# Layer mixing gated linear attention, convolution, spatial gating, then a ReLU-squared feed-forward

A Trainium2 kernel in Tile, and a series of changes to it. Each change is traced through the code, then its result is given.

The kernel takes 17 token tiles of 128 rows through four stages that hand results on through DRAM tiles such as `hT_d`, `mix_d` and `x1_d`. The first stage normalises and projects each tile and forms two-way chunked linear-attention products; the second, walking `order`, adds the gated convolution, the spatial gating and the attention output. A `Conv` gives its taps and norms as a generator, so `run(pending, n)` spreads them between the matmuls of later tiles and, through the first GA iterations, into the third stage, which applies `w_out`. The fourth stage runs the feed-forward in two groups, GA and GB, with `split` and `mm3` forming each product from three F32R matmuls. Semaphores come from the tracked tile accesses, and tags such as `raw`, `xp`, `cacc`, `y`, `z` and `g` share a fixed number of slots whose reuse is ordered by the last access of the earlier tile.

## The inputs

The reference program's inputs, by name, type and shape:

~~~text
x_prompt: float32 [1, 128, 1024]
x_sample: float32 [1, 2048, 1024]
c: float32 [1, 1024]
state_gla: float32 [1, 1, 2, 4, 64, 128]
c_ctx: float32 [1024]
w_mod: float32 [1, 1024, 6144]
b_mod: float32 [1, 6144]
norm1_g: float32 [1, 1024]
w_in: float32 [1, 1024, 2592]
w_a_gate: float32 [1, 2, 16, 256]
b_a_gate: float32 [1, 2, 256]
a_norm_g: float32 [1, 128]
w_dw: float32 [1, 31, 1, 256]
b_ln_g: float32 [1, 256]
b_ln_b: float32 [1, 256]
c_ln_g: float32 [1, 256]
c_ln_b: float32 [1, 256]
w_s: float32 [1, 4, 128, 128]
b_s: float32 [1, 4, 128]
w_out: float32 [1, 1024, 1024]
norm2_g: float32 [1, 1024]
w_ff1: float32 [1, 1024, 4096]
w_ff2: float32 [1, 4096, 1024]
final_g: float32 [1024]
~~~

## The kernel

This version passes the check below.

~~~python
import itertools
from contextlib import ExitStack
import concourse.bass as bass
import concourse.tile as tile
from concourse import mybir
from concourse.masks import make_identity
from concourse._compat import with_exitstack
F32 = mybir.dt.float32
F32R = mybir.dt.float32r
U32 = mybir.dt.uint32
AF = mybir.ActivationFunctionType
ALU = mybir.AluOpType
AX = mybir.AxisListType
PSUM = bass.MemoryType.PSUM
DRAM = bass.MemoryType.DRAM
P = 128
D = 1024
KD = D // P
NT = 17
NTOK = NT * P
H = 4
DK = 64
DV = 128
CH = 64
W_CONV = 31
PAD = W_CONV // 2
ROW = 64
DFF = 4096
EPS = 1e-6
C_LR = 1536
C_GLU = 1568
C_UV = 2080
GELU_A = 1.0 / 0.044715
GELU_S = 0.7978845608028654 * 0.044715
@with_exitstack
def tile_hybrid(
    ctx: ExitStack,
    tc: tile.TileContext,
    x_prompt, x_sample, c, state_gla, c_ctx, w_mod, b_mod, norm1_g, w_in,
    w_a_gate, b_a_gate, a_norm_g, w_dw, b_ln_g, b_ln_b, c_ln_g, c_ln_b,
    w_s, b_s, w_out, norm2_g, w_ff1, w_ff2, final_g,
    y_prompt, y_sample, new_state,
):
    nc = tc.nc
    V, S, G, T = nc.vector, nc.scalar, nc.gpsimd, nc.tensor
    ld = nc.sync
    st = nc.gpsimd
    def x_rows(t):
        return x_prompt[0] if t == 0 else x_sample[0, (t - 1) * P:t * P, :]
    def y_rows(t):
        return y_prompt[0] if t == 0 else y_sample[0, (t - 1) * P:t * P, :]
    def act(out, in_, func, scale=1.0, bias=0.0, **kw):
        S.activation(out=out, in_=in_, func=func, scale=scale, bias=bias, **kw)
    def stt(out, in0, scalar, in1, op0, op1):
        V.scalar_tensor_tensor(out=out, in0=in0, scalar=scalar, in1=in1, op0=op0, op1=op1)
    dram = ctx.enter_context(tc.tile_pool(name="dram", bufs=1, space=DRAM))
    hT_d = [dram.tile([P, 2, KD, P], F32R, name=f"hT_d{t}") for t in range(NT)]
    qd_d = [dram.tile([P, 512], F32, name=f"qd_d{t}") for t in range(NT)]
    oi_d = [dram.tile([P, 512], F32, name=f"oi_d{t}") for t in range(NT)]
    ss_d = [dram.tile([P, 512], F32, name=f"ss_d{n}") for n in range(2 * NT)]
    mix_d = [dram.tile([P, KD, P], F32, name=f"mix_d{t}") for t in range(NT)]
    x1_d = [dram.tile([P, D], F32, name=f"x1_d{t}") for t in range(NT)]
    mod_d = dram.tile([2, 4096], F32, name="mod_d")
    h2_d = [dram.tile([P, 2, KD, P], F32R, name=f"h2_d{t}") for t in range(NT)]
    const = ctx.enter_context(tc.tile_pool(name="const", bufs=1))
    ident = const.tile([P, P], F32, name="ident")
    make_identity(nc, ident)
    dec = const.tile([P, NT, H, 2], F32, name="dec")
    mhalf = const.tile([P, H], F32, name="mhalf")
    V.memset(mhalf, -0.5)
    rawp = ctx.enter_context(tc.tile_pool(name="rawp", bufs=1))
    psp = ctx.enter_context(tc.tile_pool(name="psp", bufs=4, space=PSUM))
    def raw():
        return rawp.tile([P, D], F32, tag="raw", name="raw", bufs=3)
    def xp_tile():
        return rawp.tile([P, 1536], F32, tag="xp", name="xp", bufs=3)
    def cacc():
        return rawp.tile([P, D], F32, tag="cacc", name="cacc", bufs=1)
    def zbank():
        return psp.tile([P, 512], F32, tag="z", name="z", bufs=4)
    def gbank():
        return psp.tile([P, 512], F32, tag="g", name="g", bufs=4)
    def rstd_of(out, ss, n, eps=EPS):
        V.tensor_scalar(out, ss, 1.0 / n, eps, op0=ALU.mult, op1=ALU.add)
        G.tensor_tensor(out=out, in0=out, in1=mhalf[:, 0:out.shape[-1]], op=ALU.pow)
    def gelu2(out, ps, tmp):
        act(tmp, ps, AF.Square)
        stt(tmp, tmp, GELU_A, ps, ALU.add, ALU.mult)
        act(tmp, tmp, AF.Tanh, scale=GELU_S)
        stt(out, tmp, 1.0, ps, ALU.add, ALU.mult)
    def fm_cols(pool, vec, n, name):
        t_ = pool.tile([P, n], F32, name=name)
        ld.dma_start(out=t_, in_=vec.rearrange("(k p) -> p k", p=P), allow_slow_non_contiguous=True)
        return t_
    def split(hi, lo, src):
        S.copy(out=hi, in_=src)
        V.tensor_tensor(out=lo, in0=src, in1=hi.bitcast(F32), op=ALU.subtract)
    def mm3(ps, lh, ll, rh, rl, first, last):
        T.matmul(ps, lh, rh, start=first, stop=False)
        T.matmul(ps, lh, rl, start=False, stop=False)
        T.matmul(ps, ll, rh, start=False, stop=last)
    with ExitStack() as p1:
        wp = p1.enter_context(tc.tile_pool(name="wp1", bufs=1))
        cp = p1.enter_context(tc.tile_pool(name="cp1", bufs=1))
        sb = p1.enter_context(tc.tile_pool(name="sb1", bufs=2))
        cs = cp.tile([16, P], F32, name="cs")
        ld.dma_start(out=cs[0:8], in_=c_ctx.rearrange("(k p) -> k p", p=P))
        ld.dma_start(out=cs[8:16], in_=c[0].rearrange("(k p) -> k p", p=P))
        sg0 = cp.tile([16, P], F32, name="sg0")
        first = S.activation(out=sg0, in_=cs, func=AF.Tanh, scale=0.5)
        with tc.issue_after(first.ins):
            S.preload_act_table_set("natural_log_exp_and_others")
        V.tensor_scalar(sg0, sg0, 0.5, 0.5, op0=ALU.mult, op1=ALU.add)
        V.tensor_tensor(out=sg0, in0=sg0, in1=cs, op=ALU.mult)
        pc = gbank()
        T.transpose(pc[:, 0:16], sg0, ident[0:16, 0:16])
        sc = cp.tile([P, 2, KD], F32, name="sc")
        V.tensor_copy(out=sc.rearrange("p c k -> p (c k)"), in_=pc[:, 0:16])
        def prep_load(t):
            xt = xp_tile()[:, 0:D]
            ld.dma_start(out=xt, in_=x_rows(t))
            xn = xp_tile()[:, 0:D]
            ssq = sb.tile([P, 1], F32, name="ssq", bufs=4)
            act(xn, xt, AF.Square, accum_out=ssq)
            rstd_of(ssq, ssq, D)
            V.tensor_scalar(xn, xt, ssq, None, op0=ALU.mult)
            return xn
        xn0 = prep_load(0)
        bm = cp.tile([2, 2 * D], F32, name="bm")
        ld.dma_start(out=bm, in_=b_mod[0:1, 0:2 * D].broadcast_to([2, 2 * D]))
        g1 = fm_cols(cp, norm1_g[0], KD, "g1")
        pm = [zbank() for _ in range(4)]
        for k in range(KD):
            for hf_ in range(2):
                wm = raw()
                ld.dma_start(out=wm, in_=w_mod[0, k * P:(k + 1) * P, hf_ * D:(hf_ + 1) * D])
                for q in range(2):
                    T.matmul(pm[2 * hf_ + q][0:2, :], sc[:, :, k], wm[:, q * 512:(q + 1) * 512],
                             start=k == 0, stop=k == KD - 1)
        for q in range(4):
            V.tensor_tensor(out=bm[:, q * 512:(q + 1) * 512], in0=pm[q][0:2, :], in1=bm[:, q * 512:(q + 1) * 512],
                            op=ALU.add)
        pc = gbank()
        for o in range(16):
            T.transpose(pc[:, 2 * o:2 * o + 2], bm[:, o * P:(o + 1) * P], ident[0:2, 0:2])
        sh1 = cp.tile([P, 2, KD], F32, name="sh1")
        s1 = cp.tile([P, 2, KD], F32, name="s1")
        pcv = pc[:, 0:32].rearrange("p (a k c) -> p a c k", a=2, c=2)
        V.tensor_copy(out=sh1, in_=pcv[:, 0])
        for cd in range(2):
            stt(s1[:, cd, :], pcv[:, 1, cd, :], 1.0, g1, ALU.add, ALU.mult)
        wh, wl = [], []
        rlr = cp.tile([P, KD, 32], F32, name="rlr")
        ld.dma_start(out=rlr, in_=w_in[0, :, C_LR:C_LR + 32].rearrange("(k p) n -> p k n", p=P))
        for k in range(KD):
            rw = raw()
            ld.dma_start(out=rw, in_=w_in[0, k * P:(k + 1) * P, 0:D])
            a_h = wp.tile([P, 1056], F32R, name=f"wh{k}")
            a_l = wp.tile([P, 1056], F32R, name=f"wl{k}")
            split(a_h[:, 0:768], a_l[:, 0:768], rw[:, 0:768])
            split(a_h[:, 784:1040], a_l[:, 784:1040], rw[:, 768:1024])
            for i, o in ((0, 768), (1, 1040)):
                split(a_h[:, o:o + 16], a_l[:, o:o + 16], rlr[:, k, i * 16:(i + 1) * 16])
            wh.append(a_h)
            wl.append(a_l)
        wg = cp.tile([P, H, 2, DK], F32R, name="wg")
        wgf = sb.tile([P, H, 2, DK], F32, name="la")
        V.memset(wgf, 0.0)
        for base in (0, 32, 64):
            for z in range(2):
                ld.dma_start(out=wgf[base + 16 * z:base + 16 * (z + 1), :, z, :],
                             in_=w_a_gate[0, z].rearrange("r (h k) -> r h k", h=H))
        for z in range(2):
            ld.dma_start(out=wgf[96:97, :, z, :], in_=b_a_gate[0, z:z + 1].rearrange("o (h k) -> o h k", h=H))
            ld.dma_start(out=wgf[97:98, :, z, :], in_=b_a_gate[0, z:z + 1].rearrange("o (h k) -> o h k", h=H))
        wgh = sb.tile([P, H, 2, DK], F32R, name="la")
        S.copy(out=wgh, in_=wgf)
        V.tensor_tensor(out=wg, in0=wgf, in1=wgh.bitcast(F32), op=ALU.subtract)
        S.copy(out=wg[0:64], in_=wgh[0:64].bitcast(F32))
        S.copy(out=wg[96:97], in_=wgh[96:97].bitcast(F32))
        tri = [cp.tile([P, P], F32, name=f"tri{z}") for z in range(2)]
        msk = [cp.tile([P, H, CH], F32, name=f"msk{z}") for z in range(2)]
        for z in range(2):
            G.memset(tri[z], 1.0 / 16.0)
            sgn = 1 if z == 0 else -1
            G.affine_select(out=tri[z], in_=tri[z], pattern=[[sgn, P]], compare_op=ALU.is_ge,
                            fill=0.0, base=0, channel_multiplier=-sgn)
            G.memset(tri[z][0:64, 64:128], 0.0)
            G.memset(tri[z][64:128, 0:64], 0.0)
            for h in range(H):
                V.tensor_copy(out=msk[z][0:64, h, :], in_=tri[z][0:64, 0:64])
                V.tensor_copy(out=msk[z][64:128, h, :], in_=tri[z][64:128, 64:128])
        NB = 2
        lrT = [cp.tile([P, P], F32R, name=f"lrT{i}") for i in range(NB)]
        atm = [[cp.tile([P, H, CH], F32, name=f"atm{z}{i}") for i in range(NB)] for z in range(2)]
        abd = [cp.tile([P, H, P], F32, name=f"abd{i}") for i in range(NB)]
        for i in range(NB):
            V.memset(lrT[i][96:98, :].bitcast(F32), 1.0)
            for z in range(2):
                G.memset(atm[z][i], 0.0)
            G.memset(abd[i], 0.0)
        oneh = cp.tile([P, 2, 2], F32, name="oneh")
        V.memset(oneh, 0.0)
        V.memset(oneh[:, 0, 0:1], 1.0)
        V.memset(oneh[:, 1, 1:2], 1.0)
        macc = [None]
        def mod_half(b, half):
            c0 = 2 * D + b * 512
            if half == 0:
                macc[0] = cacc().rearrange("p (c n) -> p c n", c=2)
            acc = macc[0]
            for kq in range(2):
                k0 = half * 4 + kq * 2
                wm = raw().rearrange("p (k n) -> p k n", k=2)
                ld.dma_start(out=wm, in_=w_mod[0, k0 * P:(k0 + 2) * P, c0:c0 + 512]
                             .rearrange("(k p) n -> p k n", p=P))
                for kk in range(2):
                    k = k0 + kk
                    for cd in range(2):
                        if k == 0:
                            V.tensor_scalar(acc[:, cd, :], wm[:, kk, :], sc[:, cd, k:k + 1], None, op0=ALU.mult)
                        else:
                            stt(acc[:, cd, :], wm[:, kk, :], sc[:, cd, k:k + 1], acc[:, cd, :], ALU.mult, ALU.add)
            if half == 1:
                pr = gbank()
                for cd in range(2):
                    T.matmul(pr[0:2, :], oneh[:, cd, :], acc[:, cd, :], start=cd == 0, stop=cd == 1)
                br = sb.tile([2, 512], F32, name="br", bufs=1)
                ld.dma_start(out=br, in_=b_mod[0:1, c0:c0 + 512].broadcast_to([2, 512]))
                V.tensor_tensor(out=br, in0=pr[0:2, :], in1=br, op=ALU.add)
                st.dma_start(out=mod_d[:, b * 512:(b + 1) * 512], in_=br)
        def new_ss():
            return sb.tile([P, 512], F32, name="ss", bufs=4)
        s_cur = new_ss()
        V.memset(s_cur[0:64, :], 0.0)
        s_prev = None
        ctx_b = None
        def prep(t, xn):
            cd = 0 if t == 0 else 1
            hf = sb.tile([P, KD, P], F32, name="hf", bufs=1)
            hT = sb.tile([P, 2, KD, P], F32R, name="hT", bufs=3)
            for kh in range(2):
                pt = gbank()
                for kk in range(4):
                    k = kh * 4 + kk
                    T.transpose(pt[:, kk * P:(kk + 1) * P], xn[:, k * P:(k + 1) * P], ident)
                for kk in range(4):
                    k = kh * 4 + kk
                    act(hf[:, k, :], pt[:, kk * P:(kk + 1) * P], AF.Identity, scale=s1[:, cd, k:k + 1],
                        bias=sh1[:, cd, k:k + 1])
                ks = slice(kh * 4, kh * 4 + 4)
                split(hT[:, 0, ks], hT[:, 1, ks], hf[:, ks])
            st.dma_start(out=hT_d[t], in_=hT)
            return hT
        hT_next = prep(0, xn0)
        for t in range(NT):
            hT = hT_next
            if t + 1 < NT:
                hT_next = prep(t + 1, prep_load(t + 1))
            i = t % NB
            pz = zbank()
            for k in range(KD):
                mm3(pz, hT[:, 0, k], hT[:, 1, k], wh[k][:, 0:512], wl[k][:, 0:512], k == 0, k == KD - 1)
            qk = sb.tile([P, 2, H, 2, DK], F32, name="qk", bufs=1)
            for a in range(2):
                src = pz[:, a * 256:(a + 1) * 256].rearrange("p (h k) -> p h k", h=H).unsqueeze(2) \
                    .broadcast_to([P, H, 2, DK])
                if a == 0:
                    S.mul(qk[:, 0], src, DK ** -0.5)
                else:
                    S.copy(out=qk[:, 1], in_=src)
            plr = [zbank() for _ in range(2)]
            for half in range(2):
                w0 = 512 + half * 272
                for k in range(KD):
                    mm3(plr[half][:, 0:272], hT[:, 0, k], hT[:, 1, k], wh[k][:, w0:w0 + 272], wl[k][:, w0:w0 + 272],
                        k == 0, k == KD - 1)
            lr = sb.tile([P, 32], F32, name="lr")
            v_sb = sb.tile([P, 512], F32, name="v_sb", bufs=2)
            for half in range(2):
                V.tensor_copy(out=lr[:, half * 16:(half + 1) * 16], in_=plr[half][:, 256:272])
                S.copy(out=v_sb[:, half * 256:(half + 1) * 256], in_=plr[half][:, 0:256])
            pt = gbank()
            T.transpose(pt[0:32, 0:P], lr, ident)
            lt = lrT[i]
            S.copy(out=lt[0:32, :], in_=pt[0:32, 0:P])
            V.tensor_tensor(out=lt[32:64, :], in0=pt[0:32, 0:P], in1=lt[0:32, :].bitcast(F32), op=ALU.subtract)
            S.copy(out=lt[64:96, :], in_=lt[0:32, :].bitcast(F32))
            pl = gbank()
            T.matmul(pl, lt[0:98, :], wg[0:98].rearrange("p h z k -> p (h z k)"), start=True, stop=True)
            la = sb.tile([P, H, 2, DK], F32, name="la")
            laf = la.rearrange("p h z k -> p (h z k)")
            act(laf, pl, AF.Abs)
            act(laf, laf, AF.Exp, scale=-1.0)
            act(laf, laf, AF.Ln, bias=1.0)
            stt(laf, pl, 0.0, laf, ALU.min, ALU.subtract)
            pb = gbank()
            pbv = pb.rearrange("p (h t) -> p h t", h=H)
            for h in range(H):
                for z in range(2):
                    T.matmul(pbv[z * 64:(z + 1) * 64, h, :], la[:, h, z, :], tri[z], start=True, stop=True)
            qd = sb.tile([P, H, P], F32, name="qd", bufs=2)
            kd = sb.tile([P, H, P], F32, name="kd", bufs=2)
            ke = sb.tile([P, H, P], F32, name="ke", bufs=1)
            bl = sb.tile([P, H, 2], F32, name="bl")
            pbc = pb.rearrange("p (h c t) -> p h c t", h=H, c=2)
            V.tensor_copy(out=bl[0:64], in_=pbc[0:64, :, :, CH - 1])
            V.tensor_copy(out=bl[64:128], in_=pbc[64:128, :, :, 0])
            act(kd, pbv, AF.Exp, scale=-1.0)
            act(qd, pbv, AF.Exp)
            V.tensor_tensor(out=ke.rearrange("p h (c t) -> p (h c) t", c=2),
                            in0=bl.rearrange("p h c -> p (h c)").unsqueeze(2).broadcast_to([P, 8, CH]),
                            in1=pb.rearrange("p (a t) -> p a t", a=8), op=ALU.subtract)
            act(dec[:, t], bl, AF.Exp)
            act(ke, ke, AF.Exp)
            pq = [gbank().rearrange("p (h t) -> p h t", h=H) for _ in range(2)]
            for a in (1, 0):
                for h in range(H):
                    T.transpose(pq[a][:, h, :], qk[:, a, h].rearrange("p z k -> p (z k)"), ident)
            V.tensor_tensor(out=kd, in0=kd, in1=pq[1], op=ALU.mult)
            V.tensor_tensor(out=qd, in0=qd, in1=pq[0], op=ALU.mult)
            V.tensor_tensor(out=ke, in0=ke, in1=pq[1], op=ALU.mult)
            st.dma_start(out=qd_d[t], in_=qd.rearrange("p h t -> p (h t)"))
            for z in range(2):
                pa = gbank().rearrange("p (h t) -> p h t", t=CH)
                zz = slice(z * 64, (z + 1) * 64)
                for h in range(H):
                    for cc in range(2):
                        cs_ = slice(cc * CH, (cc + 1) * CH)
                        T.matmul(pa[cs_, h, :], kd[zz, h, cs_], qd[zz, h, cs_], start=True, stop=True)
                V.copy_predicated(atm[z][i], msk[z].bitcast(U32), pa[:, 0:H, :])
            for cc in range(2):
                cs_ = slice(cc * CH, (cc + 1) * CH)
                G.tensor_tensor(out=abd[i][cs_, :, cs_], in0=atm[0][i][cs_], in1=atm[1][i][cs_], op=ALU.add)
            pk = gbank()
            for h in range(H):
                T.transpose(pk[:, h * P:(h + 1) * P], ke[:, h, :], ident)
            kT = sb.tile([P, 512], F32, name="kT", bufs=1)
            S.copy(out=kT, in_=pk)
            for cc in range(2):
                cs_ = slice(cc * CH, (cc + 1) * CH)
                pd = gbank()
                for h in range(H):
                    hs = slice(h * P, (h + 1) * P)
                    T.matmul(pd[:, hs], kT[cs_, hs], v_sb[cs_, hs], start=True, stop=True)
                n = 2 * t + cc
                nxt = new_ss()
                for h in range(H):
                    hs = slice(h * P, (h + 1) * P)
                    stt(nxt[0:64, hs], s_cur[0:64, hs], dec[0:64, t, h, cc:cc + 1], pd[0:64, hs], ALU.mult, ALU.add)
                if n == 0:
                    ctx_b = sb.tile([P, 512], F32, name="ctxb", bufs=1)
                    S.copy(out=ctx_b[64:128, :], in_=pd[64:128, :])
                elif n != 2:
                    S.copy(out=s_prev[64:128, :], in_=pd[64:128, :])
                    st.dma_start(out=ss_d[n - 1], in_=s_prev)
                if n == 1:
                    for h in range(H):
                        hs = slice(h * P, (h + 1) * P)
                        stt(ctx_b[64:128, hs], s_prev[64:128, hs], dec[64:128, 0, h, 0:1], ctx_b[64:128, hs],
                            ALU.mult, ALU.add)
                    st.dma_start(out=new_state[0, 0, 1].rearrange("h k v -> k h v"),
                                 in_=ctx_b[64:128, :].rearrange("k (h v) -> k h v", h=H))
                    st.dma_start(out=new_state[0, 0, 0].rearrange("h k v -> k h v"),
                                 in_=nxt[0:64, :].rearrange("k (h v) -> k h v", h=H))
                    V.memset(s_cur[64:128, :], 0.0)
                    st.dma_start(out=ss_d[1], in_=s_cur)
                    s_cur = new_ss()
                    ld.dma_start(out=s_cur[0:64, :].rearrange("k (h v) -> k h v", h=H),
                                 in_=state_gla[0, 0, 0].rearrange("h k v -> k h v"))
                elif n == 2 * NT - 1:
                    ld.dma_start(out=s_cur[64:128, :].rearrange("k (h v) -> k h v", h=H),
                                 in_=state_gla[0, 0, 1].rearrange("h k v -> k h v"))
                    st.dma_start(out=ss_d[n], in_=s_cur)
                else:
                    s_prev = s_cur
                    s_cur = nxt
            po = gbank()
            for h in range(H):
                T.matmul(po[:, h * DV:(h + 1) * DV], abd[i][:, h, :], v_sb[:, h * DV:(h + 1) * DV],
                         start=True, stop=True)
            oi = sb.tile([P, 512], F32, name="oi", bufs=1)
            S.copy(out=oi, in_=po)
            st.dma_start(out=oi_d[t], in_=oi)
            if t >= 1:
                mod_half((t - 1) // 2, (t - 1) % 2)
    with ExitStack() as p2:
        wa = p2.enter_context(tc.tile_pool(name="wp2a", bufs=1))
        wb = p2.enter_context(tc.tile_pool(name="wp2b", bufs=1))
        cp = p2.enter_context(tc.tile_pool(name="cp2", bufs=1))
        sb = p2.enter_context(tc.tile_pool(name="sb2", bufs=2))
        wh, wl, gh, gl = [], [], [], []
        for k in range(KD):
            rw = raw()
            ld.dma_start(out=rw, in_=w_in[0, k * P:(k + 1) * P, C_GLU:C_GLU + D])
            a_h = wa.tile([P, D], F32R, name=f"wh2{k}")
            a_l = wa.tile([P, D], F32R, name=f"wl2{k}")
            split(a_h, a_l, rw)
            wh.append(a_h)
            wl.append(a_l)
        for k in range(0, KD, 2):
            rw = raw().rearrange("p (k n) -> p k n", k=2)
            ld.dma_start(out=rw, in_=w_in[0, k * P:(k + 2) * P, D:D + 512].rearrange("(k p) n -> p k n", p=P))
            a_h = wb.tile([P, 2, 512], F32R, name=f"gh{k}")
            a_l = wb.tile([P, 2, 512], F32R, name=f"gl{k}")
            split(a_h, a_l, rw)
            gh += [a_h[:, 0], a_h[:, 1]]
            gl += [a_l[:, 0], a_l[:, 1]]
        ang = fm_cols(cp, a_norm_g[0], 1, "ang")
        blg = fm_cols(const, b_ln_g[0], 2, "blg")
        blb = fm_cols(const, b_ln_b[0], 2, "blb")
        clg = fm_cols(cp, c_ln_g[0], 2, "clg")
        for v_ in (ang, blg, blb, clg):
            V.tensor_scalar(v_, v_, 0.5, None, op0=ALU.mult)
        wdr = cp.tile([W_CONV, 256], F32, name="wdr")
        ld.dma_start(out=wdr, in_=w_dw[0, :, 0, :])
        wd = const.tile([P, 2, W_CONV], F32, name="wd")
        for ct in range(2):
            pt = gbank()
            T.transpose(pt[:, 0:W_CONV], wdr[:, ct * P:(ct + 1) * P], ident[0:W_CONV, 0:W_CONV])
            V.tensor_scalar(wd[:, ct, :], pt[:, 0:W_CONV], 0.5, None, op0=ALU.mult)
        wsr = sb.tile([P, H, P], F32, name="sg")
        ld.dma_start(out=wsr, in_=w_s[0].rearrange("h p q -> p h q"))
        wsT = cp.tile([P, H, P], F32, name="wsT")
        pt = gbank()
        for h in range(H):
            T.transpose(pt[:, h * P:(h + 1) * P], wsr[:, h, :], ident)
        V.tensor_copy(out=wsT.rearrange("p h q -> p (h q)"), in_=pt)
        cbr = sb.tile([P, 256], F32, name="cbr", bufs=1)
        ld.dma_start(out=cbr, in_=c_ln_b[0:1, :].broadcast_to([P, 256]))
        bsr = cp.tile([1, H, P], F32, name="bsr")
        ld.dma_start(out=bsr, in_=b_s[0:1])
        one1 = cp.tile([1, 64], F32, name="one1")
        V.memset(one1, 1.0)
        tcn = cp.tile([P, 2, P], F32, name="tcn")
        pt = gbank()
        for h in range(H):
            o_ = pt[(h % 2) * 64:(h % 2 + 1) * 64, (h // 2) * P:(h // 2 + 1) * P]
            T.matmul(o_, cbr[:, h * 64:(h + 1) * 64], wsT[:, h, :], start=True, stop=False)
            T.matmul(o_, one1, bsr[:, h, :], start=False, stop=True)
        V.tensor_scalar(tcn.rearrange("p a b -> p (a b)"), pt[:, 0:256], 0.5, None, op0=ALU.mult)
        def normalize(out, in_, eps):
            bst = const.tile([P, 6], F32, name="bst", bufs=2)
            V.bn_stats(bst, in_)
            mv = const.tile([P, 3], F32, name="mv", bufs=2)
            V.bn_aggr(mv[:, 0:2], bst)
            rstd_of(mv[:, 1:2], mv[:, 1:2], 1, eps)
            stt(mv[:, 2:3], mv[:, 0:1], -1.0, mv[:, 1:2], ALU.mult, ALU.mult)
            act(out, in_, AF.Identity, scale=mv[:, 1:2], bias=mv[:, 2:3])
        class Conv:
            def __init__(self, tiles):
                self.tiles = tiles
                self.rw = P if tiles[0] == 0 else ROW
                self.nr = len(tiles) * P // self.rw
                n = 2 * self.nr * (self.rw + 2 * PAD)
                self.xp = xp_tile()[:, 0:n].rearrange("p (c r w) -> p c r w", c=2, r=self.nr)
                for ct in range(2):
                    G.memset(self.xp[:, ct, :, 0:PAD], 0.0)
                    G.memset(self.xp[:, ct, :, PAD + self.rw:], 0.0)
            def put(self, t, src):
                r = self.tiles.index(t) * P // self.rw
                n = P // self.rw
                for ct in range(2):
                    S.copy(out=self.xp[:, ct, r:r + n, PAD:PAD + self.rw],
                           in_=src[:, ct * P:(ct + 1) * P].rearrange("p (r w) -> p r w", r=n))
            def steps(self):
                nt = len(self.tiles) * P
                self.acc = cacc().rearrange("p (c n) -> p c n", c=2)
                def tap(ct, w):
                    o_ = self.acc[:, ct, 0:nt].rearrange("p (r w) -> p r w", r=self.nr)
                    i_ = self.xp[:, ct, :, w:w + self.rw]
                    if w == 0:
                        V.tensor_scalar(o_, i_, wd[:, ct, 0:1], None, op0=ALU.mult)
                    else:
                        stt(o_, i_, wd[:, ct, w:w + 1], o_, ALU.mult, ALU.add)
                def norm(j):
                    t = self.tiles[j]
                    js = slice(j * P, (j + 1) * P)
                    pc = gbank()
                    for ct in range(2):
                        T.transpose(pc[:, ct * P:(ct + 1) * P], self.acc[:, ct, js], ident)
                    tmp = raw()
                    yb = tmp[:, 0:256]
                    normalize(yb, pc[:, 0:256], EPS)
                    pc = gbank()
                    for ct in range(2):
                        T.transpose(pc[:, ct * P:(ct + 1) * P], yb[:, ct * P:(ct + 1) * P], ident)
                    ob = tmp[:, 256:512].rearrange("p (c n) -> p c n", c=2)
                    th = tmp[:, 512:768].rearrange("p (c n) -> p c n", c=2)
                    for ct in range(2):
                        p_ = pc[:, ct * P:(ct + 1) * P]
                        act(th[:, ct, :], p_, AF.Tanh, scale=blg[:, ct:ct + 1], bias=blb[:, ct:ct + 1])
                        act(ob[:, ct, :], p_, AF.Identity, scale=blg[:, ct:ct + 1], bias=blb[:, ct:ct + 1])
                    stt(ob, th, 1.0, ob, ALU.add, ALU.mult)
                    st.dma_start(out=mix_d[t][:, 4:6, :], in_=ob)
                for w in range(W_CONV):
                    for ct in range(2):
                        yield lambda ct=ct, w=w: tap(ct, w)
                for j in range(len(self.tiles)):
                    yield lambda j=j: norm(j)
        def run(steps, n):
            for _ in range(n):
                f = next(steps, None)
                if f is None:
                    return
                f()
        cgroups = [[0], [13, 14, 15, 16], [9, 10, 11, 12], [5, 6, 7, 8], [3, 4], [1, 2]]
        order = [0] + list(range(NT - 1, 0, -1))
        conv = None
        pending = iter(())
        r_next = None
        for t in order:
            hT = sb.tile([P, 2, KD, P], F32R, name="hT2", bufs=3)
            st.dma_start(out=hT, in_=hT_d[t])
            if conv is None or t not in conv.tiles:
                conv = Conv([g for g in cgroups if t in g][0])
            pz = zbank()
            for k in range(KD):
                mm3(pz, hT[:, 0, k], hT[:, 1, k], wh[k][:, 0:512], wl[k][:, 0:512], k == 0, k == KD - 1)
            ag = sb.tile([P, 256], F32, name="ag")
            act(ag, pz[:, 256:512], AF.Tanh, scale=0.5)
            stt(ag, ag, 1.0, pz[:, 0:256], ALU.add, ALU.mult)
            pt = gbank()
            for ct in range(2):
                T.transpose(pt[:, ct * P:(ct + 1) * P], ag[:, ct * P:(ct + 1) * P], ident)
            conv.put(t, pt)
            run(pending, 6)
            pz = zbank()
            for k in range(KD):
                mm3(pz, hT[:, 0, k], hT[:, 1, k], wh[k][:, 512:1024], wl[k][:, 512:1024], k == 0, k == KD - 1)
            uv = sb.tile([P, 512], F32, name="uv")
            gelu2(uv, pz, uv)
            normalize(uv[:, 256:512], uv[:, 256:512], 4 * EPS)
            pg = gbank()
            for h in range(H):
                T.matmul(pg[(h % 2) * 64:(h % 2 + 1) * 64, (h // 2) * P:(h // 2 + 1) * P],
                         uv[:, 256 + h * 64:256 + (h + 1) * 64], wsT[:, h, :], start=True, stop=True)
            pu = gbank()
            for ct in range(2):
                T.transpose(pu[:, ct * P:(ct + 1) * P], uv[:, ct * P:(ct + 1) * P], ident)
            oc = sb.tile([P, 2, P], F32, name="oc")
            for ct in range(2):
                stt(oc[:, ct, :], pg[:, ct * P:(ct + 1) * P], clg[:, ct:ct + 1], tcn[:, ct, :], ALU.mult, ALU.add)
            V.tensor_tensor(out=oc, in0=oc, in1=pu[:, 0:256].rearrange("p (c n) -> p c n", c=2), op=ALU.mult)
            st.dma_start(out=mix_d[t][:, 6:8, :], in_=oc)
            run(pending, 6)
            pz = zbank()
            for k in range(KD):
                mm3(pz, hT[:, 0, k], hT[:, 1, k], gh[k], gl[k], k == 0, k == KD - 1)
            sg = sb.tile([P, 512], F32, name="sg")
            act(sg, pz, AF.Tanh, scale=0.5)
            stt(sg, sg, 1.0, pz, ALU.add, ALU.mult)
            qd = sb.tile([P, H, P], F32, name="qd2")
            ld.dma_start(out=qd.rearrange("p h t -> p (h t)"), in_=qd_d[t])
            oi = sb.tile([P, 512], F32, name="oi2")
            ld.dma_start(out=oi, in_=oi_d[t])
            po = gbank()
            for cc in (1, 0):
                n = 2 * t + cc
                r = sb.tile([P, 512], F32, name="r", bufs=4)
                ld.dma_start(out=r, in_=ss_d[n])
                if t > 0:
                    if r_next is not None:
                        tn, cn = (n + 1) // 2, (n + 1) % 2
                        for h in range(H):
                            hs = slice(h * P, (h + 1) * P)
                            stt(r[64:128, hs], r_next[64:128, hs], dec[64:128, tn, h, cn:cn + 1], r[64:128, hs],
                                ALU.mult, ALU.add)
                    r_next = r
                cs_ = slice(cc * CH, (cc + 1) * CH)
                for h in range(H):
                    hs = slice(h * P, (h + 1) * P)
                    T.matmul(po[cs_, hs], qd[:, h, cs_], r[:, hs], start=True, stop=True)
            V.tensor_tensor(out=oi, in0=oi, in1=po, op=ALU.add)
            osq = sb.tile([P, 512], F32, name="osq", bufs=1)
            s4 = sb.tile([P, H], F32, name="s4")
            for h in range(H):
                hs = slice(h * P, (h + 1) * P)
                act(osq[:, hs], oi[:, hs], AF.Square, accum_out=s4[:, h:h + 1])
            rstd_of(s4, s4, DV)
            for h in range(H):
                hs = slice(h * P, (h + 1) * P)
                S.mul(osq[:, hs], oi[:, hs], s4[:, h:h + 1])
            V.tensor_tensor(out=oi, in0=osq, in1=sg, op=ALU.mult)
            pt = gbank()
            for h in range(H):
                T.transpose(pt[:, h * P:(h + 1) * P], oi[:, h * P:(h + 1) * P], ident)
            oa = sb.tile([P, 512], F32, name="oa", bufs=1)
            S.mul(oa, pt, ang[:, 0:1])
            st.dma_start(out=mix_d[t][:, 0:4, :], in_=oa.rearrange("p (h t) -> p h t", h=H))
            run(pending, 6)
            if t == conv.tiles[0]:
                pending = itertools.chain(pending, conv.steps())
    GA, GB = list(range(16, 7, -1)), list(range(7, -1, -1))
    BLK = 3 * P
    NF = DFF // P
    CF = 2
    WB = 14
    wp = ctx.enter_context(tc.tile_pool(name="wp3", bufs=1))
    hp = ctx.enter_context(tc.tile_pool(name="hp", bufs=1))
    yp = ctx.enter_context(tc.tile_pool(name="yp", bufs=1))
    def wtile():
        return wp.tile([P, D], F32R, tag="w", name="w", bufs=WB)
    def ytile(dt=F32):
        return yp.tile([P, D], dt, tag="y", name="y", bufs=9)
    def xtile(dt=F32):
        return sb.tile([P, D], dt, tag="ex", name="ex", bufs=2)
    def h2_block():
        return [hp.tile([P, KD, BLK], F32R, tag=f"h2{a}", name=f"h2{a}", bufs=3) for a in range(2)]
    def g2row(dst, cd):
        ld.dma_start(out=dst, in_=mod_d[cd:cd + 1, 3 * D:4 * D].broadcast_to([P, D]))
    h2 = {}
    with ExitStack() as p3:
        sb = p3.enter_context(tc.tile_pool(name="sb3", bufs=2))
        wh, wl = [], []
        for k in range(KD):
            rw = raw()
            ld.dma_start(out=rw, in_=w_out[0, k * P:(k + 1) * P, :])
            a_h = wtile()
            a_l = wtile() if k < KD - 2 else ytile(F32R)
            split(a_h, a_l, rw)
            wh.append(a_h)
            wl.append(a_l)
        g1r = ytile()
        ld.dma_start(out=g1r, in_=mod_d[1:2, 0:D].broadcast_to([P, D]))
        g2 = fm_cols(sb, norm2_g[0], KD, "g2")
        sh2 = sb.tile([P, 2, KD], F32, name="sh2", bufs=1)
        s2 = sb.tile([P, 2, KD], F32, name="s2", bufs=1)
        for cd in range(2):
            ld.dma_start(out=sh2[:, cd, :], in_=mod_d[cd, D:2 * D].rearrange("(k p) -> p k", p=P),
                         allow_slow_non_contiguous=True)
            ld.dma_start(out=s2[:, cd, :], in_=mod_d[cd, 2 * D:3 * D].rearrange("(k p) -> p k", p=P),
                         allow_slow_non_contiguous=True)
            stt(s2[:, cd, :], s2[:, cd, :], 1.0, g2, ALU.add, ALU.mult)
        for grp in (GA, GB):
            for j, t in enumerate(grp):
                cd = 0 if t == 0 else 1
                if t == 0:
                    g1r = ytile()
                    ld.dma_start(out=g1r, in_=mod_d[0:1, 0:D].broadcast_to([P, D]))
                if grp is GA and j < 8:
                    run(pending, 20 if j < 7 else 1000)
                mt = ytile()
                ld.dma_start(out=mt, in_=mix_d[t].rearrange("p k t -> p (k t)"))
                mh, ml = xtile(F32R), xtile(F32R)
                split(mh, ml, mt)
                x1 = ytile()
                ld.dma_start(out=x1, in_=x_rows(t))
                tmp = ytile()
                for half in range(2):
                    fs = slice(half * 512, (half + 1) * 512)
                    pz = zbank()
                    for k in range(KD):
                        ks = slice(k * P, (k + 1) * P)
                        mm3(pz, mh[:, ks], ml[:, ks], wh[k][:, fs], wl[k][:, fs], k == 0, k == KD - 1)
                    V.tensor_tensor(out=tmp[:, fs], in0=pz, in1=g1r[:, fs], op=ALU.mult)
                    V.tensor_tensor(out=x1[:, fs], in0=tmp[:, fs], in1=x1[:, fs], op=ALU.add)
                st.dma_start(out=x1_d[t], in_=x1)
                ssq = sb.tile([P, 1], F32, name="ssq3", bufs=2)
                act(tmp, x1, AF.Square, accum_out=ssq)
                rstd_of(ssq, ssq, D)
                V.tensor_scalar(tmp, x1, ssq, None, op0=ALU.mult)
                hf = tmp.rearrange("p (k t) -> p k t", k=KD)
                for kq in range(2):
                    pt = gbank()
                    for kk in range(4):
                        k = kq * 4 + kk
                        T.transpose(pt[:, kk * P:(kk + 1) * P], tmp[:, k * P:(k + 1) * P], ident)
                    for kk in range(4):
                        k = kq * 4 + kk
                        act(hf[:, k, :], pt[:, kk * P:(kk + 1) * P], AF.Identity, scale=s2[:, cd, k:k + 1],
                            bias=sh2[:, cd, k:k + 1])
                if grp is GA:
                    if j % 3 == 0:
                        h2[0, j // 3] = h2_block()
                    b_ = h2[0, j // 3]
                    js = slice(j % 3 * P, (j % 3 + 1) * P)
                    split(b_[0][:, :, js], b_[1][:, :, js], hf)
                else:
                    hs2 = [raw().bitcast(F32R).rearrange("p (k t) -> p k t", k=KD) for _ in range(2)]
                    split(hs2[0], hs2[1], hf)
                    for a in range(2):
                        st.dma_start(out=h2_d[t][:, a], in_=hs2[a])
    sb = ctx.enter_context(tc.tile_pool(name="sb4", bufs=2))
    def epilogue(t, y):
        cd = 0 if t == 0 else 1
        if rows["cd"] != cd:
            rows["g2"] = cacc()
            g2row(rows["g2"], cd)
            rows["cd"] = cd
        x1 = raw()
        ld.dma_start(out=x1, in_=x1_d[t])
        V.tensor_tensor(out=y, in0=y, in1=rows["g2"], op=ALU.mult)
        V.tensor_tensor(out=x1, in0=x1, in1=y, op=ALU.add)
        ssq = sb.tile([P, 1], F32, name="ssq4", bufs=4)
        act(y, x1, AF.Square, accum_out=ssq)
        rstd_of(ssq, ssq, D)
        stt(y, x1, ssq, fgr, ALU.mult, ALU.mult)
        st.dma_start(out=y_rows(t), in_=y)
    rows = {"cd": None, "g2": None}
    fgr = sb.tile([P, D], F32, name="fgr", bufs=1)
    ld.dma_start(out=fgr, in_=final_g.unsqueeze(0).broadcast_to([P, D]))
    ya = {}
    def ff1(gi, grp, b, nt, w1):
        ft = xp_tile().bitcast(F32R).rearrange("p (f a n) -> p f a n", f=CF, a=2)
        n = nt * P
        for ff in range(CF):
            pf = zbank()
            for k in range(KD):
                ks = slice(k * P, (k + 1) * P)
                mm3(pf[:, 0:n], w1[ff][0][:, ks], w1[ff][1][:, ks], h2[gi, b][0][:, k, 0:n], h2[gi, b][1][:, k, 0:n],
                    k == 0, k == KD - 1)
            rl = sb.tile([P, BLK], F32, name="rl", bufs=2)
            act(rl[:, 0:n], pf[:, 0:n], AF.Relu)
            V.tensor_tensor(out=rl[:, 0:n], in0=rl[:, 0:n], in1=rl[:, 0:n], op=ALU.mult)
            split(ft[:, ff, 0, 0:n], ft[:, ff, 1, 0:n], rl[:, 0:n])
        return ft
    def ff2(gi, grp, b, nt, ft, w2, first, last):
        for jj in range(nt):
            j = b * 3 + jj
            js = slice(jj * P, (jj + 1) * P)
            if first:
                ya[gi, j] = ytile()
            y = ya[gi, j]
            for half in range(2):
                hs = slice(half * 512, (half + 1) * 512)
                py = gbank()
                for ff in range(CF):
                    mm3(py, ft[:, ff, 0, js], ft[:, ff, 1, js], w2[ff][0][:, hs], w2[ff][1][:, hs],
                        ff == 0, ff == CF - 1)
                if first:
                    V.tensor_copy(out=y[:, hs], in_=py)
                else:
                    V.tensor_tensor(out=y[:, hs], in0=py, in1=y[:, hs], op=ALU.add)
            if last:
                epilogue(grp[j], y)
    prev = None
    for gi, grp in enumerate((GA, GB)):
        nblk = (len(grp) + 2) // 3
        for fc in range(NF // CF):
            w1, w2 = [], []
            for ff in range(CF):
                f = fc * CF + ff
                rw = raw()
                ld.dma_start(out=rw.rearrange("p (k n) -> p k n", k=KD),
                             in_=w_ff1[0, :, f * P:(f + 1) * P].rearrange("(k p) n -> p k n", p=P))
                w1.append((wtile(), wtile()))
                split(w1[-1][0], w1[-1][1], rw)
            for ff in range(CF):
                f = fc * CF + ff
                rw = raw()
                ld.dma_start(out=rw, in_=w_ff2[0, f * P:(f + 1) * P, :])
                w2.append((wtile(), wtile()))
                split(w2[-1][0], w2[-1][1], rw)
            for b in range(nblk):
                nt = min(3, len(grp) - 3 * b)
                if gi == 1 and fc == 0:
                    h2[1, b] = h2_block()
                    for jj in range(nt):
                        for a in range(2):
                            st.dma_start(out=h2[1, b][a][:, :, jj * P:(jj + 1) * P], in_=h2_d[grp[3 * b + jj]][:, a])
                ft = ff1(gi, grp, b, nt, w1)
                if prev is not None:
                    ff2(*prev)
                prev = (gi, grp, b, nt, ft, w2, fc == 0, fc == NF // CF - 1)
    ff2(*prev)
_INS = ['x_prompt', 'x_sample', 'c', 'state_gla', 'c_ctx', 'w_mod', 'b_mod', 'norm1_g', 'w_in',
        'w_a_gate', 'b_a_gate', 'a_norm_g', 'w_dw', 'b_ln_g', 'b_ln_b', 'c_ln_g', 'c_ln_b',
        'w_s', 'b_s', 'w_out', 'norm2_g', 'w_ff1', 'w_ff2', 'final_g']
_OUTS = [((1, 128, 1024), 'float32'), ((1, 2048, 1024), 'float32'), ((1, 1, 2, 4, 64, 128), 'float32')]
def kernel(**inputs):
    import numpy as _np
    import concourse.bacc as _bacc
    import concourse.tile as _tile
    from concourse import mybir as _mybir
    from concourse.bass_utils import run_bass_kernel_spmd as _run
    nc = _bacc.Bacc("TRN2", target_bir_lowering=False, num_devices=1)
    arrays, args = {}, []
    for name in _INS:
        a = _np.ascontiguousarray(inputs[name])
        arrays[f"in_{name}_dram"] = a
        args.append(nc.dram_tensor(f"in_{name}_dram", a.shape, _mybir.dt.from_np(a.dtype), kind="ExternalInput").ap())
    for i, (shape, dtype) in enumerate(_OUTS):
        dt = _mybir.dt.from_np(_np.dtype(dtype))
        args.append(nc.dram_tensor(f"out_{i}_dram", shape, dt, kind="ExternalOutput").ap())
    with _tile.TileContext(nc) as tc:
        tile_hybrid(tc, *args)
    r = _run(nc, [arrays], core_ids=[0])
    return tuple(r.results[0][f"out_{i}_dram"] for i in range(len(_OUTS)))
~~~

## The check

Each version is built for the chip and then run in the instruction-level simulator with its race detector on. The run must end, and the outputs must be finite and agree with the reference within bounds. A version can fail by a data race (a PSUM bank conflict among them), a semaphore race, a deadlock, NaN or inf, wrong values, a read of memory that it has not written, or a refusal by the build. The simulator fills memory that was never written with NaN and refuses most reads of bytes that still belong to an earlier tile. Tile gives a tile its slot at its first write; tiles of one tag take their slots in the order in which the code first writes them, while other ready work may be reordered; a deadlock over slots is found when the kernel is built.

## Change 1, to the kernel above

~~~diff
--- before.py
+++ after.py
@@ -107,9 +107,8 @@
         ld.dma_start(out=cs[0:8], in_=c_ctx.rearrange("(k p) -> k p", p=P))
         ld.dma_start(out=cs[8:16], in_=c[0].rearrange("(k p) -> k p", p=P))
         sg0 = cp.tile([16, P], F32, name="sg0")
-        first = S.activation(out=sg0, in_=cs, func=AF.Tanh, scale=0.5)
-        with tc.issue_after(first.ins):
-            S.preload_act_table_set("natural_log_exp_and_others")
+        act(sg0, cs, AF.Tanh, scale=0.5)
+        S.preload_act_table_set("natural_log_exp_and_others")
         V.tensor_scalar(sg0, sg0, 0.5, 0.5, op0=ALU.mult, op1=ALU.add)
         V.tensor_tensor(out=sg0, in0=sg0, in1=cs, op=ALU.mult)
         pc = gbank()
~~~

The first Tanh now goes through `act`, and the preload of `natural_log_exp_and_others` loses the `tc.issue_after` block that queued it behind that Tanh. Two things are to be checked: whether every activation on the scalar engine runs with a table set that holds its function wherever the preload is scheduled, and whether `act` gives `sg0` the same value as the direct `S.activation` call.

`S.preload_act_table_set("natural_log_exp_and_others")` names a table set and no tile, so it can only change which set is active. Without the `tc.issue_after` block it may be placed in front of the Tanh. The Trainium skill, page "ScalarE: Activation LUTs", states that a pass of the compiler back end puts a table load before every activation that needs one, and that Copy, Identity and Abs are in every set. A Tanh behind the preload therefore gets a load if the active set lacks it. The later `AF.Square`, `AF.Exp` and `AF.Ln` are served by the same pass. Placement costs load time and changes no value.

`act` passes `out`, `in_`, `func` and `scale=0.5` to the same `S.activation` and adds `bias=0.0`. The earlier call gave no bias, so both compute tanh(0.5·`cs`). The result `first` was used only by `tc.issue_after(first.ins)`; `mm3` and `ff2` have parameters of their own with that name. `V.tensor_scalar(sg0, sg0, 0.5, 0.5, op0=ALU.mult, op1=ALU.add)` is ordered behind the Tanh by its read of `sg0`.

Verdict: it passes the check.

Result: the version passed the check.

## Change 2, on top of change 1

~~~diff
--- before.py
+++ after.py
@@ -620,7 +620,7 @@
             split(a_h, a_l, rw)
             wh.append(a_h)
             wl.append(a_l)
-        g1r = ytile()
+        g1r = cacc()
         ld.dma_start(out=g1r, in_=mod_d[1:2, 0:D].broadcast_to([P, D]))
         g2 = fm_cols(sb, norm2_g[0], KD, "g2")
         sh2 = sb.tile([P, 2, KD], F32, name="sh2", bufs=1)
@@ -676,7 +676,7 @@
                     js = slice(j % 3 * P, (j % 3 + 1) * P)
                     split(b_[0][:, :, js], b_[1][:, :, js], hf)
                 else:
-                    hs2 = [raw().bitcast(F32R).rearrange("p (k t) -> p k t", k=KD) for _ in range(2)]
+                    hs2 = [ytile(F32R).rearrange("p (k t) -> p k t", k=KD) for _ in range(2)]
                     split(hs2[0], hs2[1], hf)
                     for a in range(2):
                         st.dma_start(out=h2_d[t][:, a], in_=hs2[a])
~~~

The first `g1r` row moves from the `y` tag to `cacc`, and the `hs2` pair moves from `raw` to `ytile`. Two things are to be checked: whether the one `cacc` slot can pass between `g1r` and the `self.acc` of `pending` conv steps without either waiting on the other, and whether the nine `y` slots cover every `y` tile live at once in the `GB` iterations.

Each iteration of `for t in order:` runs up to 3 × 6 = 18 steps. A `Conv` yields 62 taps and one `norm` per tile: 66 steps for [5, 6, 7, 8], 64 for [3, 4]. The former joins `pending` after t = 5, so t = 4 to 1 take its 66 and six taps of [3, 4]. Its `self.acc` then fills the one `cacc` slot, with 56 taps and two norms still to come, when `g1r` is to be first written.

These 58 steps run as 20, 20 and 18 in GA iterations j = 0, 1, 2. The norms' `pc = gbank()` tiles therefore follow the `pt = gbank()` tiles of j = 0 in tag `g`. Those hold transposes of `tmp`, computed with `in1=g1r[:, fs]`. So `g1r` waits for `self.acc`, that for `norm`, that for `pt`, and `pt` for `g1r`.

A second circle lies behind: `self.acc` of [1, 2] would wait for `g1r`, whose reader t = 1 needs that group's `mix_d[1]`. `g1r` comes earlier in `cacc`, so its load stops first. In the `y` tag no `GB` iteration first-writes more than six tiles beside `wl[6]` and `wl[7]` (six at t = 0, the second `g1r` included), so 2 + 6 = 8 of nine suffice. The build deadlocks.

Verdict: it deadlocks.

Result: the version deadlocked.

~~~text
DeadlockException: Deadlock detected!
Tile cacc_8055 (needed by I-8056, InstDMACopy from kernel.py::624) is waiting for a slot of tag 'cacc' (without tag= or offset=, a tile's tag is its name) of pool 'rawp' (bufs=1); all of that tag's slots are held by cacc_7984.
If the tiles on a line above must be live at the same time, raise bufs= for their tag or give some of them another tag.
  line 785, in kernel: with _tile.TileContext(nc) as tc:
~~~

## Change 3, on top of change 1

~~~diff
--- before.py
+++ after.py
@@ -573,14 +573,12 @@
             V.tensor_tensor(out=oi, in0=oi, in1=po, op=ALU.add)
             osq = sb.tile([P, 512], F32, name="osq", bufs=1)
             s4 = sb.tile([P, H], F32, name="s4")
-            for h in range(H):
-                hs = slice(h * P, (h + 1) * P)
-                act(osq[:, hs], oi[:, hs], AF.Square, accum_out=s4[:, h:h + 1])
+            act(osq, oi, AF.Square)
+            V.tensor_reduce(out=s4, in_=osq.rearrange("p (h v) -> p h v", h=H), axis=AX.X, op=ALU.add)
             rstd_of(s4, s4, DV)
             for h in range(H):
                 hs = slice(h * P, (h + 1) * P)
-                S.mul(osq[:, hs], oi[:, hs], s4[:, h:h + 1])
-            V.tensor_tensor(out=oi, in0=osq, in1=sg, op=ALU.mult)
+                stt(oi[:, hs], oi[:, hs], s4[:, h:h + 1], sg[:, hs], ALU.mult, ALU.mult)
             pt = gbank()
             for h in range(H):
                 T.transpose(pt[:, h * P:(h + 1) * P], oi[:, h * P:(h + 1) * P], ident)
~~~

The four per-head Square calls with `accum_out` become one Square and a `tensor_reduce`, and the scaling by `s4` and gating by `sg` become one in-place `stt` per head. Two things are to be checked: whether the reduction over `AX.X` leaves in `s4` one sum of squares per head, and whether each `stt` leaves `oi` times `s4` times `sg` for the transposes.

`act(osq, oi, AF.Square)` writes all 512 columns of `osq`. The view "p (h v) -> p h v" with h = 4 makes v = 128, equal to `DV`, and `s4` is [P, 4], the shape left when v is summed. The Trainium skill, page "VectorE: DVE Perf Modes", states that `tensor_reduce` works along the free dimension with each partition separate. Column h of `s4` thus gets the sum of squares over columns 128h to 128h + 127, the slice `hs` of that head. `rstd_of(s4, s4, DV)` then reads four complete sums.

`stt` computes (in0 op0 scalar) op1 in1, here `oi[:, hs]` times `s4[:, h:h + 1]` times `sg[:, hs]`. Output and `in0` are exactly the same elements, and the four `hs` slices are disjoint, so no call reads a column that another has replaced. The Square reads `oi` before the first `stt` overwrites it, an order kept by tile access. `oi` and `sg` both start at partition 0. After four calls all 512 columns hold the gated product that `T.transpose` reads, and `osq` is free after the reduce.

Verdict: it passes the check.

Result: the version passed the check.

## Change 4, on top of change 1

~~~diff
--- before.py
+++ after.py
@@ -635,7 +635,7 @@
             for j, t in enumerate(grp):
                 cd = 0 if t == 0 else 1
                 if t == 0:
-                    g1r = ytile()
+                    g1r = cacc()
                     ld.dma_start(out=g1r, in_=mod_d[0:1, 0:D].broadcast_to([P, D]))
                 if grp is GA and j < 8:
                     run(pending, 20 if j < 7 else 1000)
~~~

The `g1r` row loaded for `t == 0` comes from `cacc` where it came from `ytile`. Two things are to be checked: whether every `pending` conv step that uses a `self.acc` in the single `cacc` slot comes before this `g1r` is first written, and whether the last read of `g1r` precedes the first write of `rows["g2"]` in `epilogue`.

At the end of `for t in order:` the iterator `pending` holds 58 steps of group [3, 4], six taps having run in t = 1, and 64 steps of [1, 2]: 122 in all. `run(pending, 20 if j < 7 else 1000)` takes 20 in each GA iteration from j = 0, so 120 are gone after j = 5 and the last two go in j = 6. The last reads of any `self.acc`, the transposes in `norm`, therefore stand in GA. The new `g1r` is first written at t = 0, the eighth iteration of GB. The order in `cacc` is [3, 4], [1, 2], then `g1r`, each written after the previous holder's last read in the code.

This `g1r` is read only by the two `in1=g1r[:, fs]` products of t = 0, the last pass of the loop. `rows["g2"] = cacc()` is reached through `epilogue`, which `ff2` calls only when `last` is true, at `fc == NF // CF - 1`, after the `p3` block. The products need `pz` and `g1r` and nothing from `rows`, so the slot is freed for `g2row`. Tiles t = 16 to 1 still read the first `g1r` in `y`.

Verdict: it passes the check.

Result: the version passed the check.

## Change 5, on top of change 1

~~~diff
--- before.py
+++ after.py
@@ -659,7 +659,7 @@
                 act(tmp, x1, AF.Square, accum_out=ssq)
                 rstd_of(ssq, ssq, D)
                 V.tensor_scalar(tmp, x1, ssq, None, op0=ALU.mult)
-                hf = tmp.rearrange("p (k t) -> p k t", k=KD)
+                hf = ytile().rearrange("p (k t) -> p k t", k=KD)
                 for kq in range(2):
                     pt = gbank()
                     for kk in range(4):
@@ -676,7 +676,7 @@
                     js = slice(j % 3 * P, (j % 3 + 1) * P)
                     split(b_[0][:, :, js], b_[1][:, :, js], hf)
                 else:
-                    hs2 = [raw().bitcast(F32R).rearrange("p (k t) -> p k t", k=KD) for _ in range(2)]
+                    hs2 = [ytile(F32R).rearrange("p (k t) -> p k t", k=KD) for _ in range(2)]
                     split(hs2[0], hs2[1], hf)
                     for a in range(2):
                         st.dma_start(out=h2_d[t][:, a], in_=hs2[a])
~~~

`hf` gets a separate `ytile` and no longer shares `tmp`, and both `hs2` tiles are taken from `ytile` and no longer from `raw`. Two things are to be checked: whether `split` finds every `k` slice of `hf` written by the Identity activations, and whether the `y` tag's nine slots can serve each `GB` iteration, including `t == 0` with its second `g1r`, without a deadlock.

`hf` is a [P, 8, 128] view of a fresh `y` tile. Inside `for kq in range(2):` four Identity activations write `hf[:, k, :]` with `k = kq * 4 + kk`, so slices 0 to 3 are written in the first pass and 4 to 7 in the second. Each reads its own 128 columns of `pt`, the transpose of `tmp[:, k * P:(k + 1) * P]`. Both `split` calls stand after the two passes, and their reads of `hf` wait for the tracked writes, so none of the 1024 columns is unwritten.

Long-lived `y` tiles are `wl[6]`, `wl[7]` and `g1r`. One GB iteration first-writes `mt`, `x1`, `tmp`, `hf` and the two `hs2`: 3 + 6 = 9 slots with nothing freed inside it. When the next iteration begins, those six have had their last access in code, the `hs2` pair in the stores to `h2_d[t][:, a]`. At `t == 0` the first `g1r` was last read at t = 1, so its successor keeps the long-lived count at three. Every slot wait points to earlier code, so no circle closes.

Verdict: it passes the check.

Result: the version passed the check.
